# A change to a kernel

A Trainium2 kernel in Tile. Each change is traced through the code before it is run; then its result is given, and at the end why.

## The inputs

From the reference program:

~~~python
D_MODEL = 1024
BATCH = 1
SEQ = 256
DEPTH = 2
N_A_LAYERS = DEPTH // 2
N_B_LAYERS = DEPTH - N_A_LAYERS
PLE_DIM = 256
D_FF = 2816
EPS = 1e-6
N_SUBNORMS = 8
MLSTM_HEADS = 4
MLSTM_DV = D_MODEL // MLSTM_HEADS
MLSTM_DK = MLSTM_DV // 2
MLSTM_CHUNK = 128
MLSTM_QK_W = MLSTM_HEADS * MLSTM_DK
MLSTM_IN = 2 * MLSTM_QK_W + 2 * D_MODEL + 2 * MLSTM_HEADS
DIFF_HEAD_DIM = 64
DIFF_HEADS = D_MODEL // (2 * DIFF_HEAD_DIM)
Q_BLOCK = 128
DEPTH_2 = 1
N_HEADS = 16
HEAD_DIM = 64
ATTN_WIDTH = N_HEADS * HEAD_DIM
MOBA_BLOCK = 256
MOBA_TOPK = 3
MOBA_QBLOCK = 32
SSD_EXPAND = 2
SSD_INNER = SSD_EXPAND * D_MODEL
SSD_HEAD_DIM = 64
SSD_HEADS = SSD_INNER // SSD_HEAD_DIM
SSD_GROUPS = 8
SSD_STATE = 128
SSD_CONV = 4
SSD_CHUNK = 256
SSD_GN = SSD_GROUPS * SSD_STATE
SSD_CONV_CH = SSD_INNER + 2 * SSD_GN
PEER_HEADS = 8
PEER_NKEYS = 128
PEER_EXPERTS = PEER_NKEYS * PEER_NKEYS
PEER_QDIM = 256
PEER_TOPK = 16
PEER_TBLOCK = 128
N_BRANCH = 2
DEPTH_3 = 1
CHUNK = 64
D_RNN = 1280
def setup_inputs(seed=0):
    out = dict(first_inputs(seed))
    for name, value in second_inputs(seed + 1).items():
        if name != "x":
            out[name + "_2"] = value
    for name, value in third_inputs(seed + 2).items():
        if name != "x":
            out[name + "_3"] = value
    return out
def setup_inputs(seed=0):
    import zlib
    import numpy as np
    out = dict(_drawn_inputs(seed))
    spreads = {}
    factors = {'norm1_g_2': 6.719,
     'q_norm_g_2': 8.0,
     'k_norm_g_2': 8.0,
     'conv_b_2': 7.612,
     'd_skip_2': 28.792,
     'ssd_norm_g_2': 8.0,
     'norm2_g_2': 8.0,
     'w_peer_q_2': 3.027,
     'peer_keys1_2': 3.084,
     'peer_keys2_2': 3.102,
     'peer_u_2': 3.336,
     'peer_v_2': 3.048,
     'mix_norm_post_3': 16.594,
     'conv_a_b_3': 4.171,
     'b_rg_a_3': 64.0,
     'b_rg_x_3': 64.0,
     'b_merge_3': 64.0,
     'ffn_norm_post_3': 17.246,
     'conv_f_b_3': 26.649,
     'mix_norm_pre_3': 3.971,
     'ffn_norm_pre_3': 3.968}
    for name, (base, spread) in spreads.items():
        noise = np.random.default_rng([zlib.crc32(name.encode()), seed]).standard_normal(out[name].shape)
        drawn = base * np.exp(spread * noise) if base else spread * noise
        out[name] = jnp.asarray(drawn.astype(out[name].dtype))
    for name, factor in factors.items():
        out[name] = (out[name] * factor).astype(out[name].dtype)
    return out
~~~

## The kernel

This version passes the check below. Parts that the changes do not touch are left out, as marked.

~~~python
import math
from contextlib import ExitStack
import concourse.bass as bass
import concourse.tile as tile
from concourse import mybir
from concourse._compat import with_exitstack
F32 = mybir.dt.float32
F32R = mybir.dt.float32r
BF16 = mybir.dt.bfloat16
AF = mybir.ActivationFunctionType
ALU = mybir.AluOpType
AX = mybir.AxisListType
PSUM = bass.MemoryType.PSUM
P = 128
D = 1024
KB = D // P
# ... lines 17 to 22 left out
DFF = 2816
# ... lines 24 to 30 left out
def skew(units):
    live = []
    units = list(units)
# ... lines 34 to 36 left out
        live = [u for u in live if next(u, "end") != "end"]
# ... lines 38 to 46 left out
class Net:
# ... lines 48 to 81 left out
    def small(self, w=1, bufs=12):
        self.n_small += 1
        return self.sp.tile([P, w], F32, tag=f"s{w}", bufs=bufs, name=f"s{w}_{self.n_small}")
    def work(self, tag, shape, dt=F32, bufs=2):
        self.n_small += 1
        return self.wk.tile(shape, dt, tag=tag, bufs=bufs, name=f"{tag}_{self.n_small}")
# ... lines 88 to 90 left out
    def acc(self, shape=(P, 512)):
        self.n_small += 1
        return self.pa.tile(list(shape), F32, tag="acc", name=f"acc_{self.n_small}")
    def tp(self, shape=(P, 512)):
        self.n_small += 1
        return self.pt.tile(list(shape), F32, tag="tp", name=f"tp_{self.n_small}")
    def chunk(self, pieces):
        nc = self.nc
        i = len(self.plan)
        self.plan.append(pieces)
        raw = self.wp.tile([P, CH], F32, tag="raw", bufs=RAWB, name=f"raw{i}")
        nc.sync.dma_start(raw, self.d["w"][i])
        hi = self.wp.tile([P, CH], F32R, tag="wh", bufs=WB, name=f"wh{i}")
        lo = self.wp.tile([P, CH], F32R, tag="wl", bufs=WB, name=f"wl{i}")
        nc.scalar.activation(hi, raw, AF.Copy)
        nc.vector.tensor_sub(lo, raw, hi.bitcast(F32))
        return hi, lo
    def weights(self, name, pre, kbs, cols, transposed=False):
        width = sum(n for _, n in cols)
        per = CH // width
        out = []
        for i in range(0, len(kbs), per):
            group = kbs[i:i + per]
            pieces = []
            for j, kb in enumerate(group):
                off = j * width
                for c0, n in cols:
                    pieces.append((name, pre, kb * P, c0, n, off, transposed))
                    off += n
            hi, lo = self.chunk(pieces)
            for j in range(len(group)):
                out.append((hi[:, j * width:(j + 1) * width], lo[:, j * width:(j + 1) * width]))
        return out
    def mm3_all(self, terms, group):
        nc = self.nc
        left = {}
        for out, _, _ in terms:
            left[id(out)] = left.get(id(out), 0) + 1
        seen = set()
        for i in range(0, len(terms), group):
            for out, (xh, _), (wh, wl) in terms[i:i + group]:
                nc.tensor.matmul(out, xh, wh, start=id(out) not in seen, stop=False)
                seen.add(id(out))
                nc.tensor.matmul(out, xh, wl, start=False, stop=False)
# ... lines 135 to 141 stand in the diff
            wd = w[0][0].shape[1] // len(outs[t])
            cols = [(o, slice(j * wd, (j + 1) * wd)) for j, o in enumerate(outs[t])]
            for i0 in range(0, len(kbs), group):
                some = range(i0, min(i0 + group, len(kbs)))
                for i in some:
                    for o, s in cols:
                        xh, (wh, wl) = lhs[t](kbs[i])[0], w[i]
                        nc.tensor.matmul(o, xh, wh[:, s], start=first and i == 0, stop=False)
                        nc.tensor.matmul(o, xh, wl[:, s], start=False, stop=False)
# ... lines 151 to 156 stand in the diff
                self.mm3_all([(outs[t], lhs[t](kb), w[i]) for i, kb in enumerate(kbs)], 4)
    def gain(self, vec, bufs=2):
        nc = self.nc
        n = vec.shape[-1]
        self.n_small += 1
        g = self.gp.tile([P, n], F32, tag="gain", bufs=bufs, name=f"gain_{self.n_small}")
        nc.sync.dma_start(g, bass.AP(tensor=vec.tensor, offset=vec.offset, ap=[[0, P], [1, n]]))
        return g
# ... lines 165 to 173 left out
    def sumsq(self, src, scale=1.0):
        nc = self.nc
        n = src.shape[1]
        junk = self.work("junk", [P, 1024], BF16, bufs=1)
# ... lines 178 to 180 left out
    def split_T(self, src, dst_h, dst_l):
        nc = self.nc
        nb = src.shape[1] // P
        for b0 in range(0, nb, 4):
            m = min(4, nb - b0)
            tp = self.tp()
            for b in range(m):
                nc.tensor.transpose(tp[:, b * P:(b + 1) * P], src[:, (b0 + b) * P:(b0 + b + 1) * P], self.ident)
            v = tp[:, :m * P].rearrange("p (b t) -> p b t", t=P)
            nc.scalar.activation(dst_h[:, b0:b0 + m, :], v, AF.Copy)
            nc.vector.tensor_sub(dst_l[:, b0:b0 + m, :], v, dst_h[:, b0:b0 + m, :].bitcast(F32))
    def xT_tiles(self, tag, nb, bufs=1, pool=None):
# ... lines 193 to 197 left out
        hs = [h[:, :, t * P:(t + 1) * P] for t in range(2)]
        ls = [l[:, :, t * P:(t + 1) * P] for t in range(2)]
        lhs = [lambda kb, t=t: (hs[t][:, kb, :], ls[t][:, kb, :]) for t in range(2)]
        lhs.append(lambda kb: (h[:, kb, :], l[:, kb, :]))
        lhs += [h, l]
        return hs, ls, lhs
    def prenorm(self, x, g, normalize=False, pool=None):
        nc = self.nc
        hs, ls, lhs = self.xT_tiles("xT", KB, pool=pool)
        rs = []
        for t in range(2):
            xt = x[t]
            with self.tc.high_priority(offset=URGENT):
                rs.append(self.rstd(self.sumsq(xt), D))
                xg = self.work("big", [P, D])
# ... lines 213 to 216 left out
                self.split_T(xg, hs[t], ls[t])
        return lhs, rs
    def postnorm(self, x, acc, g, factor=1.0, width=D):
        nc = self.nc
        def make(t):
            a, xt = acc[t], x[t]
            with self.tc.high_priority(offset=URGENT):
                r = self.rstd(self.sumsq(a), D, factor)
                h = self.work("big", [P, D])
                nc.vector.tensor_mul(h, a, g)
                xn = self.newx(t)
                for c in range(0, D, width):
                    s = slice(c, c + width)
# ... lines 230 to 250 left out
    def gemm_wide(self, lhs, nkb, name, pre, group=8):
        acc = [self.acc2() for _ in range(2)]
# ... lines 253 to 257 left out
    def gemm_tiles(self, lhs, name, pre, cols=((0, 1024),)):
        nc = self.nc
        kbs = list(range(KB))
        w = []
        def tile_(t, between=()):
# ... lines 263 to 265 left out
            between = list(between)
            halves = [slice(512 * j, 512 * j + 512) for j in range(2)]
            outs = [acc[:, s] for s in halves]
# ... lines 269 to 282 left out
    def ffn(self, x, g_pre, g_post, l, i):
# ... lines 284 to 287 left out
        lhs, rs = self.prenorm(x, gp)
        fctx = ExitStack()
        fp = fctx.enter_context(self.tc.tile_pool(name="ffn", bufs=1))
        hs, ls, hl = self.xT_tiles("hT", DFF // P, pool=fp)
        kbs = list(range(KB))
        widths = [512] * 5 + [256]
        c0 = 0
# ... lines 295 to 315 left out
        acc = self.gemm_wide(hl, DFF // P, "w_ffn_out", (l, i))
# ... lines 317 to 330 left out
        raw = self.work("sil", [P, 512])[:, :nb * n].rearrange("p (b n) -> p b n", b=nb)
# ... lines 332 to 360 left out
        for kb in range(KB):
# ... lines 362 to 374 left out
        nc.scalar.activation(f, ps, AF.Identity, bias=b)
# ... lines 376 to 387 left out
    def transposes(self, dst, src, nb, engine="act"):
# ... lines 389 to 399 left out
    def mlstm(self, x, emb, g_pre, g_post):
        nc, d = self.nc, self.d
        H, DK, DV = 4, 128, 256
        gp, gq = self.gain(g_pre), self.gain(g_post)
        with self.tc.tile_pool(name="mlstm", bufs=1) as mp:
# ... lines 405 to 408 left out
            for t in range(2):
                v1.append(mp.tile([P, H, DV], F32, name=f"v1_{t}"))
# ... lines 411 to 433 left out
            gf = mp.tile([P, 2, 2, H], F32, name="gates")
# ... lines 435 to 453 left out
            for t in range(2):
                R = self.tp([P, H, P])
# ... lines 456 to 473 left out
            bm = self.small(2 * H).rearrange("p (t h) -> p t h", t=2)
# ... lines 475 to 484 left out
            def gate(t, between=()):
# ... lines 486 to 488 left out
            qT, kT = [sq(f"mqT{t}") for t in range(2)], [sq(f"mkT{t}") for t in range(2)]
# ... lines 490 to 495 left out
            def scores(t):
                sc = self.acc([P, H, P])
# ... lines 498 to 525 left out
            hs, ls, lhy = self.xT_tiles("yT", KB, pool=mp)
# ... lines 527 to 558 left out
            project = self.gemm_tiles(lhy, "mlstm_w_out", (0,))
# ... lines 560 to 573 left out
        acc = self.gemm_wide(lhp, 2, "w_ple_proj", (l,))
# ... lines 575 to 579 left out
    def ple(self, x, l, emb, g_pre, g_post):
# ... lines 581 to 583 left out
        mp = pctx.enter_context(self.tc.tile_pool(name="ple", bufs=1, reuse_waits="tile"))
        e = []
        for t in range(2):
            e.append(mp.tile([P, D], F32, name=f"ple_e{t}"))
            nc.sync.dma_start(e[t], emb[t])
        lhs, rs = self.prenorm(x, gp)
        gate = self.gemm_tiles(lhs, "w_ple_gate", (l,))
        acc = [gate(0), gate(1)]
        def gated(t):
            sg = self.work("big", [P, D])
            nc.scalar.activation(sg, acc[t], AF.Sigmoid, scale=rs[t])
            nc.vector.tensor_mul(e[t], e[t], sg)
# ... lines 596 to 603 left out
    def shared_kv(self, x, pool):
        nc, d = self.nc, self.d
        gk = self.gain(d["kv_norm"])
        lhs, rs = self.prenorm(x, gk)
        kbs = list(range(KB))
        kT = pool.tile([P, 8, 2 * P], F32, name="kT_sh")
        v = pool.tile([2, P, D], F32, name="v_sh")
        keys = self.gemm_tiles(lhs, "w_kv", ())
        def spill_k(t, acc):
            kn = self.work("big", [P, D])
            nc.scalar.activation(kn, acc, AF.Copy, scale=rs[t])
            def half(c):
                kt = self.work("hnat", [P, 512]).rearrange("p (h s) -> p h s", h=4)
                self.transposes(kt, kn[:, 512 * c:512 * c + 512], 4, "dve")
                nc.sync.dma_start(kT[:, 4 * c:4 * c + 4, t * P:(t + 1) * P], kt)
            return [lambda c=c: half(c) for c in range(2)]
        def spill_v(c, halves):
            w = self.weights("w_kv", (), kbs, [(D + 512 * c, 512)])
            acc = [self.acc() for _ in range(2)]
            self.seg(lhs, kbs, w, [[a] for a in acc])
            for f in halves:
                f()
            for t in range(2):
                vn = self.work("sil", [P, 512])
                nc.scalar.activation(vn, acc[t], AF.Copy, scale=rs[t])
# ... lines 629 to 631 left out
        return kT, v
    def diff_attention(self, x, kv, emb, g_pre, g_post, lam_init):
        nc, d = self.nc, self.d
        gp, gq = self.gain(g_pre), self.gain(g_post)
        kbs = list(range(KB))
        with self.tc.tile_pool(name="diff", bufs=1) as mp:
            sub = self.bcast(d["diff_subln"][0], "sub", mp)
            kT = mp.tile([P, 8, 2 * P], F32, name="dkT")
            nc.sync.dma_start(kT, kv[0])
            v = mp.tile([P, 2, D], F32, name="dv")
            nc.sync.dma_start(v, kv[1].rearrange("a p d -> p a d"))
            lv = self.work("sil", [P, 512])[:, :256].rearrange("p (a b e) -> p a b e", a=2, b=2)
            nc.sync.dma_start(lv.rearrange("p a b e -> p (a b e)"), d["diff_lambda"].rearrange("a l e -> a (l e)")
                              .to_broadcast([P, 256]))
# ... lines 646 to 655 left out
            hs, ls, lhy = self.xT_tiles("yT", KB, pool=mp)
            qT = mp.tile([P, 8, 2 * P], F32, name="dqT")
            query = self.gemm_tiles(lhs, "diff_w_q", (0,))
            def queries(t):
                acc = query(t)
                qn = self.work("big", [P, D])
                nc.scalar.activation(qn, acc, AF.Copy, scale=rs[t])
                self.transposes(qT[:, :, t * P:(t + 1) * P], qn, 8)
            def unit(b0, t):
                nk = (t + 1) * P
# ... lines 666 to 680 stand in the diff
                                         self.cmask[:, None, :].to_broadcast([P, 2, P]))
                mx = self.small(4)
                nc.vector.reduce_max(out=mx.rearrange("p (a b) -> p a b", a=2), in_=sm[:, :, :, :nk], axis=AX.X)
                nc.vector.tensor_scalar(mx, mx, -0.125, None, op0=ALU.mult)
                su = self.small(4)
                for k in range(4):
                    e = sm[:, k // 2, k % 2, :nk]
                    nc.scalar.activation(e, e, AF.Exp, scale=0.125, bias=mx[:, k:k + 1], accum_out=su[:, k:k + 1])
                ri = self.small(4)
                nc.vector.reciprocal(ri, su)
                rho = self.small(2)
                nc.vector.scalar_tensor_tensor(rho, ri[:, 2:], lam, su[:, :2], op0=ALU.mult, op1=ALU.mult)
                for hh in range(2):
                    a, b = sm[:, 0, hh, :nk], sm[:, 1, hh, :nk]
                    nc.vector.scalar_tensor_tensor(a, b, rho[:, hh:hh + 1], a, op0=ALU.mult, op1=ALU.add)
                yield
                dT = mp.tile([P, 2, 2, P], F32, tag="ddT", bufs=1, name=f"ddT{u}")
                tp = self.tp([P, 2, 2, P])
                for hh in range(2):
                    for kb in range(t + 1):
                        nc.tensor.transpose(tp[:, hh, kb, :], sm[:, 0, hh, kb * P:(kb + 1) * P], self.ident)
                nc.scalar.activation(dT[:, :, :t + 1, :], tp[:, :, :t + 1, :], AF.Copy)
                o = self.tp([P, 2, P])
                for hh in range(2):
                    for kb in range(t + 1):
                        nc.tensor.matmul(o[:, hh, :], dT[:, hh, kb, :], v[:, kb, (b0 + hh) * P:(b0 + hh + 1) * P],
                                         start=kb == 0, stop=kb == t)
                os_ = mp.tile([P, 2, P], F32, tag="dos", bufs=2, name=f"dos{u}")
                nc.scalar.activation(os_, o, AF.Copy)
                ss = self.small(2)
                junk = self.work("junk", [P, 1024], BF16, bufs=1)
                for hh in range(2):
                    nc.scalar.activation(junk[:, :P], os_[:, hh, :], AF.Square, scale=ri[:, hh:hh + 1],
                                         accum_out=ss[:, hh:hh + 1])
                r = self.rstd(ss, P, 1.0 - lam_init)
                nc.vector.tensor_mul(r, r, ri[:, :2])
                for hh in range(2):
                    nc.vector.scalar_tensor_tensor(os_[:, hh, :], os_[:, hh, :], r[:, hh:hh + 1], sub,
                                                   op0=ALU.mult, op1=ALU.mult)
                yield
                self.split_T(os_.rearrange("p h e -> p (h e)"), hs[t][:, b0:b0 + 2, :], ls[t][:, b0:b0 + 2, :])
            queries(0)
            emb_ = self.embed(1, emb, mp)
            project = self.gemm_tiles(lhy, "diff_w_out", (0,))
            acc = []
            for n, _ in enumerate(skew(unit(b0, t) for t in range(2) for b0 in range(0, 8, 2))):
                if n == 0:
                    queries(1)
                if n == 1:
                    next(emb_)
                    next(emb_)
                if n == 6:
                    acc.append(project(0))
            acc.append(project(1))
# ... lines 735 to 751 left out
    def segT(self, x, kbs, w, outs):
        nc = self.nc
        for n, o in enumerate(outs):
            s = slice(n * P, (n + 1) * P)
            for i, kb in enumerate(kbs):
                (xh, xl), (wh, wl) = x(kb), w[i]
                nc.tensor.matmul(o, wh[:, s], xh, start=i == 0, stop=False)
                nc.tensor.matmul(o, wh[:, s], xl, start=False, stop=False)
                nc.tensor.matmul(o, wl[:, s], xh, start=False, stop=i == len(kbs) - 1)
    def attention(self, mp, qT, kT, v, hs, ls, logits, prep=None):
        nc = self.nc
        def unit(bq, t):
            nk = (t + 1) * P
            aux = prep(t, bq) if prep else None
# ... lines 766 to 779 stand in the diff
            su = self.small(4)
            for k in range(4):
                e = sm[:, k // 2, k % 2, :nk]
# ... lines 783 to 809 stand in the diff
        HR, BW, G = 16, 80, 4
        N = 2 * P
        kbs = list(range(KB))
        W = G * BW
        prm = mp.tile([BW, 6, HR], F32, name="lru_prm")
        nc.sync.dma_start(prm, d["lru_prm"])
        lam = prm[:, 5, :]
        a, e, u, lu, um, r = (mp.tile([BW, HR], F32, name=f"sp{i}") for i in range(6))
# ... lines 818 to 830 left out
        def unit(g):
            T = lambda tag, shape, bufs=2: mp.tile(shape, F32, tag=tag, bufs=bufs, name=f"{tag}_{g}")
# ... lines 833 to 838 left out
            w = self.weights("w_in_3", (0,), kbs, [(g * W, W)])
            acc = [self.acc() for _ in range(2)]
            self.seg(lhs, kbs, w, [[a_[:, :W]] for a_ in acc])
            for t in range(2):
                xn = mp.tile([P, W], F32, tag="xn", bufs=2, name=f"xn{g}{t}")
                nc.scalar.activation(xn, acc[t][:, :W], AF.Copy)
# ... lines 845 to 847 left out
                nc.scalar.activation(U[:, :, 3 + t * P:3 + (t + 1) * P], tp[:BW], AF.Copy)
            yield
# ... lines 850 to 858 left out
            for which, dst in ((0, rg), (1, ig)):
                for hp in range(0, G, 2):
# ... lines 861 to 863 left out
                    nc.scalar.activation(dst[:, hp:hp + 2, :], gps[:BW], AF.Sigmoid)
            yield
            gn = T("lrug", [P, 2, W], 1)
            nc.sync.dma_start(gn, ga.rearrange("t p n -> p t n")[:, :, g * W:(g + 1) * W])
            nc.vector.tensor_mul(rg, rg, c8[:, g * G:g * G + G, None].to_broadcast([BW, G, N]))
# ... lines 869 to 875 left out
            nc.vector.tensor_mul(ig, ig, th)
            for h in range(G):
                nc.vector.tensor_tensor_scan(x[:, h, :], rg[:, h, :], ig[:, h, :], 0.0, ALU.mult, ALU.add)
            yield
            for t in range(2):
                tp = self.tp()
                for h in range(G):
                    nc.tensor.transpose(tp[:, h * BW:(h + 1) * BW], x[:, h, t * P:(t + 1) * P], self.ident[:BW, :BW])
# ... lines 884 to 890 stand in the diff
        if tilewise:
            wide = [self.acc2([P, 2, 512]) for _ in range(2)]
            self.segs(lhs, kbs, [(self.weights(name, (0,), kbs, [(c0 + 512 * c, 512)]), [a[:, t, :] for t in range(2)])
                                 for c, a in enumerate(wide)])
        for c in range(0, width, 512):
            n = min(512, width - c)
            if wide:
                acc = wide.pop(0)
# ... lines 899 to 905 stand in the diff
            else:
                nc.vector.tensor_add(o[:, :, :n], acc[:, :, :n], bias[:, None, c:c + n].to_broadcast([P, 2, n]))
            nc.sync.dma_start(dst.rearrange("t p n -> p t n")[:, :, c:c + n], o[:, :, :n])
            yield
    def forget_mixer(self, x):
        nc, d = self.nc, self.d
        kbs = list(range(KB))
        gp, gq = self.gain(d["mix_norm_pre_3"][0]), self.gain(d["mix_norm_post_3"][0])
        O = 2560
        pool = lambda name, **kw: self.tc.tile_pool(name=name, bufs=1, **kw)
        with pool("spill3", space=bass.MemoryType.DRAM) as dp:
# ... lines 917 to 919 left out
            sg = dp.tile([2, 2, P, D], F32, name="sg_d")
            lhs, _ = self.prenorm(x, gp, True)
            with pool("fgt") as fp:
                cum = []
                qT = fp.tile([P, 8, 2 * P], F32, name="fqT")
                kT = fp.tile([P, 8, 2 * P], F32, name="fkT")
                def gqk():
                    yield from self.spill_proj(lhs, "w_in_3", 1280, 1280, ga, func=AF.Gelu_apprx_tanh)
                    for which, dst in ((0, qT), (1, kT)):
                        for c in range(2):
                            w = self.weights("w_in_3", (0,), kbs, [(O + which * D + 512 * c, 512)])
                            acc = self.acc2([P, 4, 2 * P])
                            self.segT(lhs[2], kbs, w, [acc[:, n, :] for n in range(4)])
                            nc.scalar.activation(dst[:, 4 * c:4 * c + 4, :], acc, AF.Copy,
                                                 scale=0.125 if which == 0 else 1.0)
                            yield
                def forget_gate():
# ... lines 937 to 939 left out
                    nc.vector.tensor_tensor_scan(c, self.ones[:n, :1].to_broadcast([n, N]), f, 0.0, ALU.mult, ALU.add)
                    yield
                    tp = self.tp([P, 2, n])
                    nat = fp.tile([P, 2, 2, n], F32, name="cum")
                    for t in range(2):
                        nc.tensor.transpose(tp[:, t, :], c[:, t * P:(t + 1) * P], self.ident[:n, :n])
                        cum.append(nat[:, t])
                    nc.vector.tensor_copy(nat[:, :, 0, :], tp)
                    nc.vector.tensor_scalar(nat[:, :, 1, :], nat[:, :, 0, :], -1.0, None, op0=ALU.mult)
                with pool("lru") as mp:
                    units = self.rg_lru(lhs, ga, ya, mp)
                    fg = forget_gate()
                    vs = self.spill_proj(lhs, "w_in_3", O + 2 * D, D, vd, tilewise=True)
                    next(vs)
                    next(fg)
                    next(units)
                    next(fg, None)
                    drain((vs, 1))
                    drain((units, 1), (gqk(), 2))
                def load_a(t):
                    out = []
                    for y, c in ((self.work("big", [P, D]), 0), (self.work("sil", [P, 512])[:, :256], D)):
                        nc.sync.dma_start(y, ya[t, :, c:c + y.shape[1]])
                        out.append((y, c))
                    return out
                with pool("fattn", reuse_waits="tile") as mp, pool("fyT", reuse_waits="tile") as yp:
                    v = mp.tile([P, 2, D], F32, name="fv")
                    nc.scalar.dma_start(v, vd.rearrange("t p n -> p t n"))
                    hs, ls, lhy = self.xT_tiles("yT", KB, pool=yp)
                    def prep(t, bq):
                        R = self.work("big", [P, D]).rearrange("p (a b) -> p a b", a=4)
                        for kb in range(t + 1):
                            tp = self.tp([P, 4, P])
                            for k in range(4):
                                self.row_bcast(tp[:, k, :], cum[kb][:, 1, 2 * bq + k:2 * bq + k + 1])
                            o = R[:, :, kb * P:(kb + 1) * P]
                            if kb == t:
                                nc.vector.tensor_add(o, tp, self.cmask[:, None, :].to_broadcast([P, 4, P]))
                            else:
                                nc.scalar.activation(o, tp, AF.Copy)
                        return R, bq
                    def logits(out, sc, t, h, aux):
                        R, bq = aux
                        nc.vector.scalar_tensor_tensor(out, sc, cum[t][:, 0, h:h + 1], R[:, h - 2 * bq, :out.shape[1]],
                                                       op0=ALU.add, op1=ALU.add)
# ... lines 985 to 991 stand in the diff
                        mt = self.xp.tile([P, D], F32, tag=f"x{t}", bufs=2, name=f"merged{t}")
                        nc.sync.dma_start(mt, sg[1, t])
# ... lines 994 to 1005 stand in the diff
                hs, ls, lhy = self.xT_tiles("yaT", 10, pool=mp)
                for t in range(2):
                    for y, c in yn[t]:
                        k = slice(c // P, (c + y.shape[1]) // P)
                        self.split_T(y, hs[t][:, k, :], ls[t][:, k, :])
                merge(1, accb)
                acca = self.gemm_wide(lhy, 10, "w_proj_a_3", (0,))
                mh, ml, lhm = self.xT_tiles("mT", KB, pool=mp)
                for t in range(2):
                    sa = self.work("big", [P, D])
                    nc.sync.dma_start(sa, sg[0, t])
# ... lines 1017 to 1019 left out
                    self.split_T(m[t], mh[t], ml[t])
                acc = self.gemm_wide(lhm, KB, "w_out_3", (0,))
                return self.postnorm(x, acc, gq)
    def conv_ffn(self, x):
        nc, d = self.nc, self.d
        F = 3072
        kbs = list(range(KB))
        gp, gq = self.gain(d["ffn_norm_pre_3"][0]), self.gain(d["ffn_norm_post_3"][0])
        with self.tc.tile_pool(name="cffn", bufs=1) as mp:
            prm = mp.tile([P, 48, 4], F32, name="convf")
            nc.sync.dma_start(prm, d["convf"])
            lhs, _ = self.prenorm(x, gp, True)
            hs, ls, hl = self.xT_tiles("hT3", F // P, pool=mp)
            N = 2 * P
            up0 = [mp.tile([P, 4, N], F32, name=f"up{half}") for half in range(2)]
            first = self.gemm_tiles(lhs, "w_up_3", (0,), [(0, 512), (F, 512)])
            for t in range(2):
                acc = first(t)
                for half in range(2):
                    nat = self.work("hnat", [P, 512])
                    nc.scalar.activation(nat, acc[:, 512 * half:512 * half + 512], AF.Copy)
                    self.transposes(up0[half][:, :, t * P:(t + 1) * P], nat, 4)
            for c in range(0, F, 512):
                ys = []
                for half in range(2):
# ... lines 1045 to 1050 left out
                    y = self.work("big", [P, D]).rearrange("p (b t) -> p b t", b=4)
                    for n in range(4):
                        b = (half * F + c) // P + n
                        nc.scalar.activation(y[:, n, :], acc[:, n, :], AF.Identity, scale=prm[:, b, 2:3],
                                             bias=prm[:, b, 3:4])
# ... lines 1056 to 1062 left out
                    ys.append(y)
# ... lines 1064 to 1066 left out
                nc.scalar.activation(h[:, b0:b0 + 4, :], ys[0], AF.Copy)
                nc.vector.tensor_sub(l[:, b0:b0 + 4, :], ys[0], h[:, b0:b0 + 4, :].bitcast(F32))
            acc = self.gemm_wide(hl, F // P, "w_down_3", (0,))
        return self.postnorm(x, acc, gq, width=OUTW)
    def block3(self, x):
        return self.conv_ffn(self.forget_mixer(x))
    def ssd(self, lhs, h_all, l_all, mp):
        nc, d = self.nc, self.d
        kbs = list(range(KB))
# ... lines 1076 to 1188 left out
        units = [unit(g) for g in range(8)]
# ... lines 1190 to 1200 left out
    def moba_qkv(self, lhs, qkd, vd, mp):
        nc, d = self.nc, self.d
        kbs = list(range(KB))
        gs = []
        for which in range(2):
# ... lines 1206 to 1211 left out
            gs.append(g)
        qacc = [self.acc2([P, 2, 512]) for _ in range(2)]
        self.segs(lhs, kbs, [(self.weights("w_in_2", (0,), kbs, [(512 * c, 512)]),
                              [a[:, t, :] for t in range(2)]) for c, a in enumerate(qacc)])
        def unit(which, c):
            if which == 0:
                acc = qacc[c]
            else:
                w = self.weights("w_in_2", (0,), kbs, [(which * D + 512 * c, 512)])
                acc = self.acc2([P, 2, 512])
                self.seg(lhs, kbs, w, [[acc[:, t, :]] for t in range(2)])
            qn = self.work("big", [P, D])
# ... lines 1224 to 1227 left out
            nc.vector.tensor_mul(qn.rearrange("p (h e) -> p h e", e=64),
                                 acc.rearrange("p t (h e) -> p (t h) e", e=64),
                                 r[:, :, None].to_broadcast([P, 16, 64]))
            yield
            qT = self.work("big", [P, D]).rearrange("p (b t) -> p b t", b=4)
            for t in range(2):
# ... lines 1234 to 1236 left out
                nc.scalar.activation(qT[:, :, t * P:(t + 1) * P], tp, AF.Copy, scale=gs[which])
            nc.sync.dma_start(qkd[which][:, 4 * c:4 * c + 4, :], qT)
        yield from skew(unit(which, c) for which in range(2) for c in range(2))
        yield from self.spill_proj(lhs, "w_in_2", 2 * D, D, vd)
    def hybrid_mixer(self, x):
        nc, d = self.nc, self.d
        kbs = list(range(KB))
        gp = self.gain(d["norm1_g_2"][0])
        pool = lambda name, **kw: self.tc.tile_pool(name=name, bufs=1, **kw)
        with pool("spill2", space=bass.MemoryType.DRAM) as dp:
            sg = dp.tile([2, 2, P, D], F32, name="sg2_d")
            qkd = dp.tile([2, P, KB, 2 * P], F32, name="qk2_d")
            vd = dp.tile([2, P, D], F32, name="v2_d")
            lhs, _ = self.prenorm(x, gp, True)
            m = []
            with pool("ssd") as mp:
                _, _, lhy = self.xT_tiles("ysT", 16, pool=mp)
                units = self.ssd(lhs, lhy[3], lhy[4], mp)
                def others():
                    yield from self.moba_qkv(lhs, qkd, vd, mp)
                    yield from self.spill_proj(lhs, "w_in_2", 10272, D, sg[0])
                drain((others(), 1), (units, 1))
                for t in range(2):
                    m.append(self.xp.tile([P, D], F32, tag=f"x{t}", bufs=2, name=f"mixed{t}"))
                    nc.sync.dma_start(m[t], sg[0, t])
# ... lines 1262 to 1265 left out
            with pool("moba", reuse_waits="tile") as mp:
# ... lines 1267 to 1272 left out
                qT, kT = (mp.tile([P, KB, 2 * P], F32, name=f"moT{i}") for i in range(2))
                for i, dst in ((0, qT), (1, kT)):
                    nc.sync.dma_start(dst, qkd[i])
                v = mp.tile([P, 2, D], F32, name="mov")
                nc.sync.dma_start(v, vd.rearrange("t p n -> p t n"))
                hs, ls, lhy = self.xT_tiles("yT", KB, pool=mp)
                def logits(out, sc, t, h, aux):
                    nk = out.shape[1]
# ... lines 1281 to 1299 stand in the diff
                    self.split_T(m[t], mh[t], ml[t])
                acc = self.gemm_wide(lhm, KB, "w_out_2", (0,))
            return self.residual(x, acc)
    def peer(self, x):
        nc, d = self.nc, self.d
        kbs = list(range(KB))
        NE, H, K = 16384, 8, 16
        U32 = mybir.dt.uint32
        gp = self.gain(d["norm2_g_2"][0])
        with self.tc.tile_pool(name="peer_d", bufs=1, space=bass.MemoryType.DRAM) as dp:
            actd = dp.tile([2, P, NE], F32, name="act_d")
            gd = dp.tile([2, P, P, P], F32, name="gate_d")
            lhs, _ = self.prenorm(x, gp, True)
            with self.tc.tile_pool(name="peer1", bufs=1) as mp:
# ... lines 1314 to 1316 left out
                qp = qctx.enter_context(self.tc.tile_pool(name="peerq", bufs=1))
                keys = qp.tile([P, 16, P], F32, name="keysT")
                nc.sync.dma_start(keys, d["keysT"])
                qT = qp.tile([P, 16, 2 * P], F32, name="pqT")
                first = [self.acc2([P, 2, 512]) for _ in range(2)]
                self.segs(lhs, kbs, [(self.weights("peer_u_2", (0,), kbs, [(512 * c, 512)], True),
                                      [a[:, t, :] for t in range(2)]) for c, a in enumerate(first)])
# ... lines 1324 to 1328 left out
                for c, a in enumerate(first):
                    activate(c, [a[:, t, :] for t in range(2)])
                for c in range(4):
# ... lines 1332 to 1334 left out
                    nc.scalar.activation(qT[:, 4 * c:4 * c + 4, :], acc, AF.Copy)
                VI = []
                for t in range(2):
                    VI.append((mp.tile([P, 16, K], F32, name=f"rV{t}"), mp.tile([P, 16, K], U32, name=f"rI{t}"),
                               mp.tile([P, 16, K], F32, name=f"rIf{t}")))
                def half_tops(t):
                    V, I, If = VI[t]
                    for q4 in range(4):
                        ps = self.tp([P, 4, P])
                        for j in range(4):
                            nc.tensor.matmul(ps[:, j, :], qT[:, 4 * q4 + j, t * P:(t + 1) * P], keys[:, 4 * q4 + j, :],
                                             start=True, stop=True)
                        sc = qp.tile([P, 4, P], F32, tag="rs", bufs=2, name=f"rs{t}{q4}")
                        nc.scalar.activation(sc, ps, AF.Copy)
                        for j in range(4):
                            b = 4 * q4 + j
                            nc.vector.max(out=V[:, b, :8], in_=sc[:, j, :])
                            nc.vector.max_index(out=I[:, b, :8], in_max=V[:, b, :8], in_values=sc[:, j, :])
                            nc.vector.match_replace(out=sc[:, j, :], in_to_replace=V[:, b, :8], in_values=sc[:, j, :],
                                                    imm_value=NEG)
                            nc.vector.max(out=V[:, b, 8:], in_=sc[:, j, :])
                            nc.vector.max_index(out=I[:, b, 8:], in_max=V[:, b, 8:], in_values=sc[:, j, :])
                        yield 5.0
                    nc.vector.tensor_copy(If, I)
                def route(t, rp):
                    T = lambda n, shape, dt=F32: rp.tile(shape, dt, tag=n, bufs=1, name=f"{n}_{t}")
                    V, _, If = VI[t]
                    SV = T("rSV", [P, H, K])
                    PS = T("rPS", [P, H, K], U32)
                    for h in range(H):
                        cd = rp.tile([P, K, K], F32, tag="rcand", bufs=2, name=f"cand{t}{h}")
                        nc.vector.tensor_add(cd, V[:, 2 * h, :, None].to_broadcast([P, K, K]),
                                             V[:, 2 * h + 1, None, :].to_broadcast([P, K, K]))
# ... lines 1368 to 1378 left out
                    sm = self.small(H)
                    nc.vector.reduce_sum(out=sm, in_=ex, axis=AX.X)
                    ri = self.small(H)
# ... lines 1382 to 1520 left out
        for name, pre, r0, c0, n, off, transposed in pieces:
# ... lines 1522 to 1547 left out
~~~

## The check

Each version is built for the chip and then run in the instruction-level simulator with its race detector on. The run must end, and the outputs must be finite and agree with the reference within bounds. A version can fail by a data race, a semaphore race, a deadlock, NaN or inf, wrong values, a read of memory that it has not written, or a refusal by the build. The simulator fills memory that was never written with NaN and refuses most reads of bytes that still belong to an earlier tile. Tile gives a tile its slot at its first write; tiles of one tag take their slots in the order in which the code first writes them, while other ready work may be reordered; a deadlock over slots is found when the kernel is built. The race detector takes semaphore waits and drains, with what follows from them, as order. Queue order serves between TensorE's matmuls and transposes, except in the row-tile case below; on another engine it does not order a compute instruction's write after an earlier compute instruction's read, whatever the distance. It also counts as data races, when nothing orders them, two engines on one PSUM bank and 32-partition quadrant, reads included; two matmuls from different row tiles of one tiling mode into one bank and quadrant; and two Pool instructions in which different Q7 cores both read or both write the same 16 partitions, the cores being counted from each operand's start partition. A wait on an engine's compute instruction covers its earlier compute instructions. Most reads of SBUF or PSUM bytes last written under another tensor's name are refused, padding included.

## Change 1, to the kernel above

~~~diff
--- before.py
+++ after.py
@@ -135,7 +135,7 @@
             for out, (_, xl), (wh, _) in terms[i:i + group]:
                 left[id(out)] -= 1
                 nc.tensor.matmul(out, xl, wh, start=False, stop=left[id(out)] == 0)
-    def seg(self, lhs, kbs, w, outs, first=True, last=True, group=2):
+    def seg(self, lhs, kbs, w, outs, first=True, last=True, group=2, between=None):
         nc = self.nc
         end = len(kbs) - 1
         for t in range(2):
@@ -151,6 +151,8 @@
                 for i in some:
                     for o, s in cols:
                         nc.tensor.matmul(o, lhs[t](kbs[i])[1], w[i][0][:, s], start=False, stop=last and i == end)
+            if t == 0 and between:
+                between()
     def segs(self, lhs, kbs, parts):
         for t in range(2):
             for w, outs in parts:
@@ -666,15 +668,14 @@
                 self.n_small += 1
                 u = self.n_small
                 sm = mp.tile([P, 2, 2, 256], F32, tag="dsm", bufs=3, name=f"dsm{u}")
-                scs = []
-                for j in range(2):
-                    sc = self.acc([P, 2, 256])
-                    scs.append(sc)
-                    r = slice(64 * j, 64 * j + 64)
-                    for hh in range(2):
+                scs = [self.acc([P, 2, 256]) for _ in range(2)]
+                for hh in range(2):
+                    for j, sc in enumerate(scs):
+                        r = slice(64 * j, 64 * j + 64)
                         nc.tensor.matmul(sc[:, hh, :nk], qT[r, b0 + hh, t * P:(t + 1) * P], kT[r, b0 + hh, :nk],
                                          start=True, stop=True)
-                    if t == 1:
+                if t == 1:
+                    for j, sc in enumerate(scs):
                         nc.scalar.activation(sm[:, j, :, :P], sc[:, :, :P], AF.Copy)
                 for j, sc in enumerate(scs):
                     nc.vector.tensor_add(sm[:, j, :, t * P:nk], sc[:, :, t * P:nk],
@@ -766,14 +767,15 @@
             self.n_small += 1
             u = self.n_small
             sm = mp.tile([P, 2, 2, 256], F32, tag="asm", bufs=2, name=f"asm{u}")
+            scs = [self.acc([P, 2, 256]) for _ in range(2)]
+            for hh in range(2):
+                for j in range(2):
+                    r = slice(64 * j, 64 * j + 64)
+                    nc.tensor.matmul(scs[j][:, hh, :nk], qT[r, bq + hh, t * P:(t + 1) * P], kT[r, bq + hh, :nk],
+                                     start=True, stop=True)
             for j in range(2):
-                sc = self.acc([P, 2, 256])
-                r = slice(64 * j, 64 * j + 64)
                 for hh in range(2):
-                    nc.tensor.matmul(sc[:, hh, :nk], qT[r, bq + hh, t * P:(t + 1) * P], kT[r, bq + hh, :nk],
-                                     start=True, stop=True)
-                for hh in range(2):
-                    logits(sm[:, hh, j, :nk], sc[:, hh, :nk], t, 2 * (bq + hh) + j, aux)
+                    logits(sm[:, hh, j, :nk], scs[j][:, hh, :nk], t, 2 * (bq + hh) + j, aux)
             mx = self.small(4)
             nc.vector.reduce_max(out=mx.rearrange("p (a b) -> p a b", a=2), in_=sm[:, :, :, :nk], axis=AX.X)
             nc.vector.tensor_scalar(mx, mx, -1.0, None, op0=ALU.mult)
@@ -783,27 +785,30 @@
                 nc.scalar.activation(e, e, AF.Exp, bias=mx[:, k:k + 1], accum_out=su[:, k:k + 1])
             ri = self.small(4)
             nc.vector.reciprocal(ri, su)
+            for hh in range(2):
+                e = sm[:, hh, :, :nk]
+                nc.vector.tensor_mul(e, e, ri[:, 2 * hh:2 * hh + 2, None].to_broadcast([P, 2, nk]))
             yield
             pTs = []
             for hh in range(2):
-                pT = mp.tile([P, 2, 2, P], F32, tag="apT", bufs=2, name=f"apT{u}_{hh}")
+                pT = mp.tile([P, 2, 2, P], F32, tag="apT", bufs=4, name=f"apT{u}_{hh}")
                 tp = self.tp([P, 2, 2, P])
                 for j in range(2):
                     for kb in range(t + 1):
                         nc.tensor.transpose(tp[:, j, kb, :], sm[:, hh, j, kb * P:(kb + 1) * P], self.ident)
                 nc.scalar.activation(pT[:, :, :t + 1, :], tp[:, :, :t + 1, :], AF.Copy)
                 pTs.append(pT)
-            o = self.tp([P, 4, 64])
+            yield
+            o = self.tp([P, 2, P])
             for hh in range(2):
-                for j in range(2):
-                    h = 2 * (bq + hh) + j
-                    for kb in range(t + 1):
-                        nc.tensor.matmul(o[:, 2 * hh + j, :], pTs[hh][:, j, kb, :], v[:, kb, h * 64:(h + 1) * 64],
-                                         start=kb == 0, stop=kb == t)
-            on = self.work("hnat", [P, 512])[:, :256]
-            nc.vector.tensor_mul(on.rearrange("p (h e) -> p h e", h=4), o, ri[:, :, None].to_broadcast([P, 4, 64]))
-            yield
-            self.split_T(on, hs[t][:, bq:bq + 2, :], ls[t][:, bq:bq + 2, :])
+                for kb in range(t + 1):
+                    for j in range(2):
+                        h = 2 * (bq + hh) + j
+                        nc.tensor.matmul(o[64 * j:64 * j + 64, hh, :], v[:, kb, h * 64:(h + 1) * 64],
+                                         pTs[hh][:, j, kb, :], start=kb == 0, stop=kb == t)
+            b = slice(bq, bq + 2)
+            nc.scalar.activation(hs[t][:, b, :], o, AF.Copy)
+            nc.vector.tensor_sub(ls[t][:, b, :], o, hs[t][:, b, :].bitcast(F32))
         return skew(unit(bq, t) for t in range(2) for bq in range(0, 8, 2))
     def rg_lru(self, lhs, ga, ya, mp):
         nc, d = self.nc, self.d
@@ -884,7 +889,7 @@
                 nc.vector.tensor_mul(gn[:, t, :], tp[:, :W], gn[:, t, :])
             nc.sync.dma_start(ya.rearrange("t p n -> p t n")[:, :, g * W:(g + 1) * W], gn)
         return skew(unit(g) for g in range(HR // G))
-    def spill_proj(self, lhs, name, c0, width, dst, bias=None, tilewise=False, func=AF.Copy):
+    def spill_proj(self, lhs, name, c0, width, dst, bias=None, tilewise=False, func=AF.Copy, between=None):
         nc = self.nc
         kbs = list(range(KB))
         wide = []
@@ -899,7 +904,7 @@
             else:
                 w = self.weights(name, (0,), kbs, [(c0 + c, n)])
                 acc = self.acc2([P, 2, 512])
-                self.seg(lhs, kbs, w, [[acc[:, t, :n]] for t in range(2)])
+                self.seg(lhs, kbs, w, [[acc[:, t, :n]] for t in range(2)], between=between)
             o = self.work("big", [P, D]).rearrange("p (t n) -> p t n", t=2)
             if bias is None:
                 nc.scalar.activation(o[:, :, :n], acc[:, :, :n], func)
@@ -985,7 +990,7 @@
                     def gates():
                         for br in range(2):
                             bm = self.gain(d["b_merge_3"][0, br])
-                            yield from self.spill_proj(lhs, "w_in_3", O + 3 * D + 16 + br * D, D, sg[br], bm)
+                            yield from self.spill_proj(lhs, "w_in_3", O + 3 * D + 16 + br * D, D, sg[br], bm, between=step)
                     project = self.gemm_tiles(lhy, "w_proj_b_3", (0,))
                     m = []
                     def merge(t, acc):
@@ -994,12 +999,14 @@
                         nc.scalar.activation(mt, mt, AF.Sigmoid)
                         nc.vector.tensor_mul(mt, mt, acc)
                         m.append(mt)
+                    units = self.attention(mp, qT, kT, v, hs, ls, logits, prep)
+                    step = lambda: next(units, None)
                     gate = gates()
-                    for n, _ in enumerate(self.attention(mp, qT, kT, v, hs, ls, logits, prep)):
-                        if n in (0, 2, 3, 4):
-                            next(gate)
-                        if n == 6:
-                            merge(0, project(0))
+                    step()
+                    for _ in range(4):
+                        next(gate)
+                        step()
+                    merge(0, project(0, [step]))
                     yn = [load_a(t) for t in range(2)]
                     accb = project(1)
             with pool("merge", reuse_waits="tile") as mp:
@@ -1281,19 +1288,23 @@
                     nc.vector.scalar_tensor_tensor(out, dist[:, 2 * P - nk:], -slopes[h], sc,
                                                    op0=ALU.mult, op1=ALU.add)
                 project = self.gemm_tiles(lhy, "w_attn_o_2", (0,))
-                def merge(t):
-                    acc = project(t)
+                def merge(t, between=()):
+                    acc = project(t, between)
                     sa = self.work("big", [P, D])
                     nc.sync.dma_start(sa, sg[1, t])
                     nc.scalar.activation(sa, sa, AF.Sigmoid)
                     nc.vector.tensor_mul(sa, sa, acc)
                     nc.vector.tensor_add(m[t], m[t], sa)
-                gates = self.spill_proj(lhs, "w_in_2", 9248, D, sg[1])
-                for n, _ in enumerate(self.attention(mp, qT, kT, v, hs, ls, logits)):
-                    if n in (0, 2):
-                        next(gates)
-                    if n == 5:
-                        merge(0)
+                units = self.attention(mp, qT, kT, v, hs, ls, logits)
+                step = lambda: next(units, None)
+                gates = self.spill_proj(lhs, "w_in_2", 9248, D, sg[1], between=step)
+                step()
+                for _ in range(2):
+                    next(gates)
+                    step()
+                merge(0, [step, step, step])
+                for _ in units:
+                    pass
                 merge(1)
                 mh, ml, lhm = self.xT_tiles("xT", KB)
                 for t in range(2):
~~~

### Trace

1. Hunks, in order.
- `seg`: new `between`, called once after the t=0 matmuls.
- `diff_attention.unit`: both `acc` banks are taken first; matmuls alternate row halves j=0 and j=1.
- `attention` scores: same reorder, with `logits` after all four matmuls.
- `attention` tail: `sm` is scaled by `ri` before the transposes; `apT` bufs go 2 to 4; a yield moves; `o` becomes [P, 2, P] with partition halves per j; `hs`/`ls` are written straight from `o`; the `hnat` tile and `split_T` go.
- `spill_proj`: forwards `between` to `seg`.
- `forget_mixer`: attention is driven by `step`, also inside `seg` and `project(0, [step])`.
- `hybrid_mixer`: the same, with `merge(0, [step, step, step])` and a final drain.

2. Score matmuls. `qT[r]` and `kT[r]` with r = 0:64 or 64:128 are two row tiles. Do two row tiles now meet in one bank? `self.acc([P, 2, 256])` is 512 fp32 = 2048 bytes, one full bank, and j=0 writes only `scs[0]`, j=1 only `scs[1]`. Both operands start on the same partition. When a bank is handed on, its columns were read by ACT or DVE after the matmuls, and the new writer waits for those readers. Different row tiles never share a bank without such a wait.

3. Two `acc` tiles live together: `spill_v`, `rg_lru` and, at t=0, the old `diff_attention` already hold two before reading either, so the tag likely has at least two slots.

4. Scaling. `k` maps to `sm[:, k//2, k%2]`, so `ri` column 2*hh+j belongs to `sm[:, hh, j]`. `ri[:, 2*hh:2*hh+2, None]` broadcast to [P, 2, nk] matches `e`. Output equals the first input element for element, both SBUF inputs start at partition 0, and Tile orders it after Exp. Dividing before the product with v is the same mathematics.

5. The new product. lhsT is `v[:, kb, h*64:(h+1)*64]` ([128 keys, 64]), rhs is `pTs[hh][:, j, kb, :]` ([128 keys, 128 queries]), so the output is [64 features, 128 queries], matching `o[64*j:64*j+64, hh, :]`. Feature h*64+e = (bq+hh)*128 + 64*j + e: block bq+hh, partition 64*j+e. That is the layout `split_T` gave. For t=0 only kb=0 is written in `pT` and only kb=0 is read.

6. Written-bits for t=1, hh=0: start j=0, start j=1, finish j=0, finish j=1, all in one bank. Does the second start clear the first group's bits? The Trainium skill's PSUM page says the cleared region is the bank times the quadrants written. j=0 writes quadrants 0 and 1, j=1 writes 2 and 3, so they are independent. hh=1 starts only after both hh=0 groups are complete, and a start clears bits, not data. K=128 in every case, so there is one row tile; the column tiles sit at 0 and 64, which is legal.

7. Evacuation: ACT writes `hs` from `o`, then DVE reads `o` and `hs`. The read of `hs` orders DVE after ACT, so the two never touch the bank together. One PSUM input only. Shapes are [P, 2, P] throughout.

8. Lifetimes. `pT` now crosses a yield, with two per unit. Whichever order `skew` advances its units, at most two units hold pairs: four tiles, four slots. `asm` is still written in stage 1 and last read in stage 2, as before. The growth is 2 x 2 KiB per partition in two pools; the total cannot be formed, since other tiles are left out.

9. `step` inside `seg`. At t=0 one bank of `acc2` is complete, t=1 has not started, and the step takes two `acc`. Is there room? In the lru phase `next(vs)` leaves `wide[1]` held while `next(units)` takes two `acc`: the same load of one `acc2` and two `acc`. `step` calls no `weights`, so weight slots are not nested. R (`big`) is written and read in one stage; the `o` of `spill_proj` comes after. No generator re-enters itself, and `step` and `units` are bound before the first `next(gate)`.

10. Ticks in `forget_mixer`. Eight units of three stages need 10 ticks if one starts per tick; the admission lines are left out, but the old `n == 5` merge fits unit 3 ending at tick index 5. New: 1 + 4 x (1 + 1) = 9, and `project(0, [step])` makes 10. `hs[0]` is complete after 6, before `project(0)`. `project(1)` needs the tenth, which is unit 7's last stage. It depends on `tile_` running its one `between` entry; the call site is in left-out lines. All gates precede `project(0)`, so the weights it keeps for t=1 are not disturbed.

11. Ticks in `hybrid_mixer`: 1 + 2 x 2 = 5 before `merge(0, ...)`. Units 0, 1 and 2 have finished, but unit 3 (t=0, bq=6) finishes at the sixth. Does `project(0)` read `hs[0]` blocks 6 and 7 before they are written? Blocks 0 to 5 exist at entry. If `tile_` runs an entry after an early group of kbs, the sixth tick writes blocks 6 and 7 before their reads. `between = list(between)` suggests entries consumed piecemeal, and three entries would fit the gaps of four two-kb chunks. A first call only after all eight kbs would read unwritten memory. The loop is left out, so this stays open. After it, 8 ticks are done, and `for _ in units` completes t=1 before `merge(1)`.

12. Remaining: `hnat` loses a user only. The `gain` order is unchanged, with `gq` held and each `bm` reusing the other slot. `load_a` takes its two `big` tiles after the last step, so no R waits behind them.

13. Weighing. No printed line produces a fault. The riskiest access is `project(0)` on `hs[0][:, 6:8]` in `hybrid_mixer` with only five ticks done; what would close it is the interleaving of `between` with the kb groups, supported by `between = list(between)` but not fully printed. If that fails, the first failure would be a read of unwritten memory. Second come the 4 KiB of extra space. The riskiest fully printed access, the two interleaved groups in `o`, closes on `o[64 * j:64 * j + 64, hh, :]`. The forecast is a pass.

Verdict before the run: it passes the check (chance of passing: 80 in 100).

### Result

The version passed the check. It also gave the right result on a Trainium2 chip.

## Why change 1 passed

A near version deadlocked:

~~~text
DeadlockException: Deadlock detected!
Tile gain_1144_20307 (needed by I-20308, InstDMACopy from kernel.py::165) is waiting for a slot of tag 'gain' of pool 'gains' (bufs=2); all of that tag's slots are held by gain_1143_20305, gain_947_12769.
Tile tp_884_12096 (needed by I-12097, InstMatmult from kernel.py::807) is waiting for a slot of tag 'tp' of pool 'tp' (bufs=2); all of that tag's slots are held by tp_882_12087, tp_883_12092.
Tile apT867_0_12086 (needed by I-12090, InstActivation from kernel.py::799) is waiting for a slot of tag 'apT' of pool 'moba' (bufs=2); all of that tag's slots are held by apT860_0_12026, apT860_1_12031.
[cut]
~~~

From that version to this one:

~~~diff
--- before.py
+++ after.py
@@ -792,5 +792,5 @@
             pTs = []
             for hh in range(2):
-                pT = mp.tile([P, 2, 2, P], F32, tag="apT", bufs=2, name=f"apT{u}_{hh}")
+                pT = mp.tile([P, 2, 2, P], F32, tag="apT", bufs=4, name=f"apT{u}_{hh}")
                 tp = self.tp([P, 2, 2, P])
                 for j in range(2):
@@ -1004,10 +1004,8 @@
                     gate = gates()
                     step()
-                    for _ in range(3):
+                    for _ in range(4):
                         next(gate)
                         step()
-                    merge(0, project(0, [step, step]))
-                    next(gate)
-                    step()
+                    merge(0, project(0, [step]))
                     yn = [load_a(t) for t in range(2)]
                     accb = project(1)
~~~

The easiest place to break is the new `yield` in `attention`, between the transposes into `apT` and the `o` matmuls. A unit's two `pT` tiles now outlive that yield, so they overlap the next unit's pair.

The near version had `bufs=2`. Its message gives the cycle in pool 'moba'. `apT867_0_12086` waits for a slot while `apT860_0_12026` and `apT860_1_12031` hold both. These are released only by the older unit's `o` matmuls. `tp_884_12096`, needed by I-12097, is likely that unit's `o`, and both `tp` slots are held by `tp_882_12087` and `tp_883_12092`. Those are likely the newer unit's transpose tiles, still waiting for the `AF.Copy` into `apT`, which is I-12090 for the first.

With `tag="apT", bufs=4` both pairs fit. The copies run, the `tp` slots come free and the older unit's `o` gets a bank. The rule comes from the message and the known handling of slots: a tag's slots must cover all tiles live in write order where the reads that would free a slot wait, as the `o` matmuls do here through `tp`, on work behind the waiting write.

The `gain` wait is likely downstream: its ids are later, and adjacent `gain_1143_20305` and `gain_1144_20307` fit a later `gp, gq` pair. The message is cut, so this is not certain.

The bank shared by the two interleaved groups in `o` holds by the PSUM page: a start clears only the quadrants written, and `o[64 * j:64 * j + 64, hh, :]` keeps the groups apart.

The trace in hindsight. The forecast was right. Step 8 decided it: two pairs across the yield, four tiles, four slots. It did not follow the `tp` slots, where the cycle with two `apT` slots closes. Steps 10 and 11 rested on left-out lines of `skew` and `tile_`, and step 8's space total could not be formed. The pass settles that the build finds room, that `project(0)` in `hybrid_mixer` reads no unwritten blocks of `hs[0]`, and that ten ticks suffice in `forget_mixer`. The chip result supports the quadrant argument of step 6.

To carry over. When a yield is put between a tile's write and its last read in skewed units, count that tag's slots for both overlapping units, and follow the PSUM tiles that wait on it for a cycle.
